# A change to a kernel

A Trainium2 kernel in raw Bass. Each change is traced through the code before it is run; then its result is given, and at the end why.

## The inputs

From the reference program:

~~~python
D_MODEL = 1024
BATCH = 1
SEQ = 256
DEPTH = 2
GRID_W = 64
HEAD_DIM = 64
NORM_EPS = 1e-6
RW_HEADS = 8
RW_DIM = RW_HEADS * HEAD_DIM
DECAY_RANK = 64
ICLR_RANK = 64
GATE_RANK = 128
RWKV_GN_EPS = 64e-5
RW_IN = 3 * RW_DIM + DECAY_RANK + ICLR_RANK + GATE_RANK
ATT_HEADS = 8
ATT_KV_HEADS = 2
ATT_DIM = ATT_HEADS * HEAD_DIM
ATT_KV_DIM = ATT_KV_HEADS * HEAD_DIM
ATT_IN = ATT_DIM + 2 * ATT_KV_DIM
Q_BLOCK = 128
ROPE_THETA = 10000.0
E_IN = RW_IN + ATT_IN
GLA_HEADS = 4
GLA_DK = D_MODEL // 2
GLA_DV = D_MODEL
GLA_DKH = GLA_DK // GLA_HEADS
GLA_DVH = GLA_DV // GLA_HEADS
GLA_GATE_RANK = 16
GLA_GATE_NORM = 16.0
GLA_CHUNK = 64
O_IN = 2 * GLA_DK + GLA_DV + GLA_GATE_RANK + GLA_DV
D_FF = 2816
N_EXPERTS = 8
TOP_K = 2
D_FF_EXPERT = 3584
MOE_BLOCK = 128
N_EVEN = (DEPTH + 1) // 2
N_ODD = DEPTH // 2
kernel_name = 'hybrid_rwkv7_gqa_gla_moe_encoder'
~~~

The reference program's inputs, by name, type and shape:

~~~text
x: float32 [1, 256, 1024]
e_norm1: float32 [1, 1024]
e_w_in: float32 [1, 1024, 2560]
e_shift_mu: float32 [1, 1792]
e_w0_f: float32 [1, 512]
e_w_up_f: float32 [1, 64, 512]
e_w0_b: float32 [1, 512]
e_w_up_b: float32 [1, 64, 512]
e_a0_f: float32 [1, 512]
e_a_up_f: float32 [1, 64, 512]
e_a0_b: float32 [1, 512]
e_a_up_b: float32 [1, 64, 512]
e_g_up: float32 [1, 128, 512]
e_k_k: float32 [1, 512]
e_k_a: float32 [1, 512]
e_r_k: float32 [1, 512]
e_gn_w: float32 [1, 512]
e_gn_b: float32 [1, 512]
e_q_norm: float32 [1, 64]
e_k_norm: float32 [1, 64]
e_w_out: float32 [1, 1024, 1024]
e_norm2: float32 [1, 1024]
e_ffn_gate: float32 [1, 1024, 2816]
e_ffn_up: float32 [1, 1024, 2816]
e_ffn_down: float32 [1, 2816, 1024]
o_norm1: float32 [1, 1024]
o_w_in: float32 [1, 1024, 3088]
o_gate_up_f: float32 [1, 16, 512]
o_gate_bias_f: float32 [1, 512]
o_gate_up_b: float32 [1, 16, 512]
o_gate_bias_b: float32 [1, 512]
o_out_norm: float32 [1, 256]
o_w_out: float32 [1, 1024, 1024]
o_norm2: float32 [1, 1024]
o_router: float32 [1, 1024, 8]
o_exp_gate: float32 [1, 8, 1024, 3584]
o_exp_up: float32 [1, 8, 1024, 3584]
o_exp_down: float32 [1, 8, 3584, 1024]
~~~

## The kernel

This version passes the check below. Parts that the changes do not touch are left out, as marked.

~~~python
import concourse.bass as bass
from concourse import mybir
from contextlib import ExitStack
import numpy as np
D, S = 1024, 256
P = 128
KT = D // P
TT = S // P
HD = 64
RW = 512
RT = RW // P
C = 64
NCH = S // C
RW_IN = 3 * RW + 64 + 64 + 128
ATT = 512
FF = 2816
FT = FF // P
E = 8
FE = 3584
FET = FE // P
CAP = 96
PASSES = -(-S // CAP)
GH = 4
GRANK = 16
RING = 4
GROUP = 3
# ... lines 27 to 30 left out
G_IN0 = 0
N_IN0 = 7
G_OUT0 = G_IN0 + N_IN0
N_OUT0 = 3
G_FFN = G_OUT0 + N_OUT0
G_IN1 = G_FFN + FT
N_IN1 = 8
G_OUT1 = G_IN1 + N_IN1
N_OUT1 = 3
G_MOE = G_OUT1 + N_OUT1
LEVELS = [1, 2, 4, 8, 16, 32]
def layout(parts):
    at, out = 0, {}
# ... lines 44 to 47 left out
CONST, N_CONST = layout(
# ... lines 49 to 57 left out
SMALL, N_SMALL = layout(
    [("up_f", RW), ("up_b", RW), ("g_up", RW), ("router", KT * E), ("w_gd", KT * GRANK)]
)
A_, R_, B_, K_ = 0, 2048, 4096, 6144
V_, GATE_, BONUS_, TEMP_ = 8192, 9216, 10240, 11264
# ... lines 63 to 68 left out
T_OUT0 = T_IN0 + 20
T_IN1 = T_OUT0 + KT
T_OUT1 = T_IN1 + 24
def program(nc, io):
    f32, i32, u32, f32r = mybir.dt.float32, mybir.dt.int32, mybir.dt.uint32, mybir.dt.float32r
# ... lines 74 to 76 left out
    mul, add, sub = ALU.mult, ALU.add, ALU.subtract
    ctx = ExitStack()
    def sb(name, shape, dt=f32):
        return ctx.enter_context(nc.sbuf_tensor(name, shape, dt))
    def sem(name):
        return ctx.enter_context(nc.semaphore(name))
    with ctx:
        ring = sb("ring", [P, RING, GROUP * D])
        xT = sb("xT", [P, KT, S])
        xn = sb("xn", [P, KT, S])
        const = sb("const", [P, N_CONST])
        param = sb("param", [P, N_PARAM])
        small = sb("small", [P, N_SMALL])
        rstd = sb("rstd", [P, S])
        scratch = nc.alloc_sbuf_tensor_at("scratch", [P, N_SCRATCH], f32, offset=TOP - 4 * N_SCRATCH)
        psum = ctx.enter_context(nc.psum_tensor("bank", [P, 8, 512], f32))
        ps = [psum[:, i] for i in range(8)]
        def cst(name):
            a, b = CONST[name]
            return const[:, a:b]
        def par(name, i=0):
            a = PARAM[name][0] + i
            return param[:, a:a + 1]
# ... lines 100 to 102 left out
        def area(at, *shape):
            n = int(np.prod(shape))
            v = scratch[:, at:at + n]
            if len(shape) == 1:
                return v
            names = "abcde"[:len(shape)]
            return v.rearrange(f"p ({' '.join(names)}) -> p {' '.join(names)}", **dict(zip(names, shape)))
        def two(b, n=2):
            return ps[b][:, :].rearrange("p (a b) -> p a b", a=n)
        def parts(name, at, shape):
            return tuple(nc.alloc_sbuf_tensor_at(f"{name}_{part}", [P] + shape, f32r, offset=TOP - 4 * (N_SCRATCH - a))
                         for part, a in zip(("high", "low"), at))
# ... lines 115 to 120 left out
        def split_product(out, left, right, start, stop, **flags):
            nc.tensor.matmul(out, left[0], right[0], start=start, stop=False, **flags)
            nc.tensor.matmul(out, left[0], right[1], start=False, stop=False, **flags)
            return nc.tensor.matmul(out, left[1], right[0], start=False, stop=stop, **flags)
# ... lines 125 to 129 left out
        tile_done = sem("tile_done")
        x_high_ready, x_split_ready = sem("x_high_ready"), sem("x_split_ready")
        dve_order, act_order = sem("dve_order"), sem("act_order")
        squares_ready, sum_ready, rstd_ready, xn_ready = (sem(n) for n in ("squares_ready", "sum_ready", "rstd_ready", "xn_ready"))
        dve_steps, act_steps = [0], [0]
        def dve_then(dve, instruction):
            instruction.then_inc(dve_order, 1)
            dve_steps[0] += 1
            dve.wait_ge(dve_order, dve_steps[0])
        def act_then(act, instruction):
            instruction.then_inc(act_order, 1)
            act_steps[0] += 1
            act.wait_ge(act_order, act_steps[0])
# ... lines 143 to 155 left out
        def load_ahead(sp, first, last):
            for g in range(first + RING, last + RING):
                load_group(sp, g, stream[g])
        def piece(v, slot, n):
            return v[:, slot, n * D:(n + 1) * D]
        def tile_parts(g, n):
            return tuple(piece(v, g % 2, n).rearrange("p (k n) -> p k n", k=KT) for v in w_split)
        def tile_pair(g):
            return tuple(v[:, g % 2, 0:2 * D].rearrange("p (k m n) -> p k m n", k=KT, m=2) for v in w_split)
        def split_high(act, g, free=None):
            act.wait_ge(slot_loaded[g % RING], 16 * (g // RING + 1))
            if free:
                act.wait_ge(tile_done, free)
            for n in range(GROUP):
                high_part(piece(w_split[0], g % 2, n), piece(ring, g % RING, n)).then_inc(back_high if n == 2 else front_high, 1)
        def split_low(dve, g):
            for n in range(GROUP):
                if n < 2:
                    dve.wait_ge(front_high, 2 * g + n + 1)
                else:
                    dve.wait_ge(back_high, g + 1)
                last = low_part(piece(w_split[1], g % 2, n), piece(ring, g % RING, n), piece(w_split[0], g % 2, n))
                if n:
                    last.then_inc(back_split if n == 2 else front_split, 1)
        def tile_ready(pe, g, n):
            pe.wait_ge(back_split if n == 2 else front_split, g + 1)
        def x_high(act, src, pairs=range(4), ready=None):
            for j in pairs:
                if ready:
                    ready(j)
                high_part(x_split[0][:, 2 * j:2 * j + 2], src[:, 2 * j:2 * j + 2]).then_inc(x_high_ready, 1)
        def x_low(dve, m, src, pairs=range(4), before=0):
            for i, j in enumerate(pairs):
                dve.wait_ge(x_high_ready, 4 * m + before + i + 1)
                two_tiles = slice(2 * j, 2 * j + 2)
                low_part(x_split[1][:, two_tiles], src[:, two_tiles], x_split[0][:, two_tiles]).then_inc(x_split_ready, 1)
        def x_parts(k):
            return tuple(v[:, k] for v in x_split)
# ... lines 194 to 230 left out
        gate, bonus = area(GATE_, RT, S), area(BONUS_, RT, S)
# ... lines 232 to 238 left out
        v_tok, mix = sb("v_tok", [P, TT, P]), sb("mix", [P, 2, 14])
        shift_sums = [area(BONUS_ + 8, 2, S), area(TEMP_ + 2560, 2, S)]
        yT = xn
        probs = xn[:, 0:4].rearrange("p (u q) s -> p u q s", u=2)
        def slot_area(i, at, *shape):
            v = ring[:, i, at:at + int(np.prod(shape))]
            if len(shape) == 1:
                return v
            names = "abc"[:len(shape)]
            return v.rearrange(f"p ({' '.join(names)}) -> p {' '.join(names)}", **dict(zip(names, shape)))
# ... lines 249 to 255 left out
        factor = cols[:, 2].rearrange("p d t c -> p (d t c)")[:, 0:24].rearrange("p (s d t) -> p s d t", s=3, d=2)
# ... lines 257 to 262 left out
        def halves(v, n):
            return v[:, 2 * n:2 * n + 2]
# ... lines 265 to 279 left out
        with nc.Block(no_gpsimd_drain=True) as block:
            @block.sync
            def _(sp):
                for t in range(TT):
                    sp.dma_start(x_tok[:, t], io["x"][t * P:(t + 1) * P, :]).then_inc(x_loaded, 16)
                first = CONST["cos"][0]
                sp.dma_start(const[:, 0:first], io["const"][:, 0:first]).then_inc(consts_loaded, 16)
                sp.dma_start(param[:, :], io["param"]).then_inc(consts_loaded, 16)
                for g in range(N_IN0):
                    load_group(sp, g, stream[g])
                    if g == 1:
                        sp.dma_start(const[:, first:], io["const"][:, first:]).then_inc(rest_loaded, 16)
                        sp.dma_start(small[:, :], io["small"]).then_inc(rest_loaded, 16)
# ... lines 293 to 367 left out
                    nc.tensor.matmul(ps[4 + n][:, 0:b - a], cst("headsum"), sq_qk[:, a:b], start=True, stop=True).then_inc(qk_sum_ready, 1)
# ... lines 369 to 394 left out
                            last = nc.tensor.matmul(ps[bank][:, :], cst("headsum"), halves(kk_sq, n), start=True, stop=True)
# ... lines 396 to 410 left out
                    nc.tensor.matmul(ps[n][:, :], cst("headsum"), halves(bonus, n), start=True, stop=True).then_inc(bonus_sum, 1)
# ... lines 412 to 542 left out
            def _(dve):
# ... lines 544 to 678 left out
                for n in range(2):
                    dve.wait_ge(bonus_sum, n + 1)
                    dve_then(dve, nc.vector.tensor_tensor(halves(bonus, n), two(n), halves(v_in, n), mul))
        def tile8(at):
            return area(at, 8, C)
        slots = []
        for q in range(2):
            at = TEMP_ + q * 8 * 512
# ... lines 687 to 694 stand in the diff
                 "y_taken", "s_ready", "state_ready")
        (grams_ready, grams_taken_dve, grams_taken_act, w_ready, w_copied, u_ready, u_copied, y_ready, y_taken, s_ready,
         state_ready) = (sem(n) for n in names)
        level_done = [sem(f"level_done{q}") for q in range(2)]
        zx_ready = [sem(f"zx_ready{q}") for q in range(2)]
        step_ready = [sem(f"step_ready{q}") for q in range(2)]
        steps_set = sem("steps_set")
        def both(name):
            return cst(name).rearrange("p (d n) -> p d n", d=2).unsqueeze(2).to_broadcast([P, 2, RT, C])
        def dirs(v):
            return v.rearrange("p (d t) n -> p d t n", d=2)
        def bank8(b):
            return ps[b][:, :].rearrange("p (a n) -> p a n", n=C)
        def gram_groups(s):
            return 8 * min(s, 2) + 7 * max(s - 2, 0)
        def act_groups(s):
            return 4 * min(s, 2) + 3 * max(s - 2, 0)
        def turned_v(s, p, d, t):
            if s < 2:
                return slots[s]["Vt"][p, RT * d + t]
            return slots[NCH - 1 - s]["Vt"][p, RT * (1 - d) + t]
# ... lines 716 to 726 stand in the diff
                    c = s if d == 0 else NCH - 1 - s
                    return v[HD * h:HD * (h + 1), d, t, c * C:(c + 1) * C]
                def v_chunk(s, d, t, h):
                    c = s if d == 0 else NCH - 1 - s
                    return v_in[HD * h:HD * (h + 1), t, c * C:(c + 1) * C]
                def grams(s):
                    a_and_r = area(A_, 2, 2, RT, S)
                    def wait_for_bank(dve_count, act_count):
                        if s % 2:
                            if dve_count:
                                pe.wait_ge(grams_taken_dve, 4 * (s - 1) + dve_count)
                            if act_count:
                                pe.wait_ge(grams_taken_act, act_groups(s - 1) + act_count)
# ... lines 740 to 744 left out
                    for bank, left, dve_count, act_count in ((1, B, (2, 2), 1), (3, K, (3, 4), 0)):
                        for d in range(2):
                            wait_for_bank(dve_count[d], act_count)
                            c = s if d == 0 else NCH - 1 - s
                            for t in range(RT):
                                for h in range(2):
                                    rows = slice(HD * h, HD * (h + 1))
# ... lines 752 to 761 left out
                def rows(n, d, h):
                    h = (h + n * d) % 2
                    return slice(HD * h, HD * (h + 1))
                def level(n, q):
                    step, zx, end = slots[q]["steps"][n], slots[q]["ZX"], n == len(LEVELS) - 1
# ... lines 767 to 786 left out
                def recur(s):
# ... lines 788 to 795 left out
                        last = nc.tensor.matmul(bank8(2)[p, j], o["AK"][p, j], turned_v(s, p, d, t), start=(s == 0), stop=True)
# ... lines 797 to 800 left out
                        last = nc.tensor.matmul(bank8(3)[p, j], o["ZX"][p, j, C:], W[p, j], start=True, stop=True)
# ... lines 802 to 806 left out
                            nc.tensor.matmul(bank8(1)[p, j], o["Bt"][p, j], U[p, j], start=True, stop=False)
                            last = nc.tensor.matmul(bank8(1)[p, j], o["Kt"][p, j], turned_v(s, p, d, t), start=False, stop=True)
                        last.then_inc(s_ready, 1)
                    if s:
                        pe.wait_ge(y_taken, s)
# ... lines 812 to 815 left out
                        nc.tensor.matmul(bank8(0)[p, j], U[p, j], o["RB"][p, j], start=(s == 0), stop=False)
                        last = nc.tensor.matmul(bank8(0)[p, j], turned_v(s, p, d, t), o["RK"][p, j], start=False, stop=True)
                    last.then_inc(y_ready, 1)
                for s in range(0, NCH, 2):
                    if s:
                        pe.wait_ge(y_taken, s)
                        pe.wait_ge(state_ready, s)
                    grams(s)
                    grams(s + 1)
# ... lines 825 to 1015 stand in the diff
                    for m in range(2):
                        for k in range(KT):
                            if first and m == 0 and k % 2 == 0:
                                pe.wait_ge(x_split_ready, 4 * 2 + k // 2 + 1)
                            last = split_product(ps[PAIR_BANK[j % 4]][:, m * S:(m + 1) * S], (w[0][:, k, m], w[1][:, k, m]),
                                                 (x_gain[0][:, k], x_gain[1][:, k]), k == 0, k == KT - 1)
                        if first and m == 0:
                            norm_sum(pe, 1, squares1)
                    last.then_inc(pair_done, 1)
                def down(t, j, end=False):
                    w = tile_parts(G_FFN + j, 2)
                    pe.wait_ge(back_split, t + (G_FFN + 1))
                    pe.wait_ge(hidden_ready, t + 1)
# ... lines 1029 to 1044 left out
                for j, (kind, first, _) in enumerate(fills):
# ... lines 1046 to 1065 left out
                    else:
                        for i in range(first, first + (1 if kind == "q" else 2)):
# ... lines 1068 to 1073 left out
                            last.then_inc(tile_done, 1)
                    if j == 1:
# ... lines 1076 to 1078 left out
                        last.then_inc(scale_turned, 1)
                    if 1 <= j <= 4:
                        pe.wait_ge(low1_copied, 1)
                        pe.wait_ge(gates_loaded, 16)
                        if j >= 3:
                            pe.wait_ge(z_copied, 2 * (j - 2))
                        d, n = (j - 1) // 2, (j - 1) % 2
                        for h in (2 * n, 2 * n + 1):
                            last = nc.tensor.matmul(ps[5 + n][:, (h % 2) * S:(h % 2 + 1) * S],
                                                    gate_up[:, d * RW + h * P:d * RW + (h + 1) * P], low1[0:GRANK, :], start=True, stop=True)
# ... lines 1089 to 1095 stand in the diff
                def pair_high(j, i=0):
                    g = G_FFN + j
                    act.wait_ge(slot_loaded[g % RING], i * 16 + 16 * (g // RING + 1))
                    for n in range(2):
                        high_part(piece(w_split[0], g % 2, n), piece(ring, g % RING, n)).then_inc(front_high, 1)
                def down_high(j):
                    g = G_FFN + j
                    high_part(piece(w_split[0], g % 2, 2), piece(ring, g % RING, 2)).then_inc(back_high, 1)
                def hidden(t, j):
                    act.wait_ge(scaled_ready, t + 1)
                    nc.scalar.activation(silu_f[:, j % 2], scaled_f[:, j % 2, 0], ACT.Silu).then_inc(silu_ready, 1)
                    act.wait_ge(product_done, t + 1)
                    high_part(hidden_split[0][:, j % 2], hidden_f[:, j % 2]).then_inc(hidden_high, 1)
                act.wait_ge(tile_done, T_OUT0 + 2 * GROUP)
# ... lines 1110 to 1137 left out
                def z_copy(m):
                    d, n = m // 2, m % 2
                    act.wait_ge(z_ready, m + 1)
                    for h in (2 * n, 2 * n + 1):
                        nc.scalar.activation(G[:, d, h], ps[5 + n][:, (h % 2) * S:(h % 2 + 1) * S], ACT.Identity,
                                             bias=par("bias_b" if d else "bias_f", h)).then_inc(z_copied, 1)
                split = 2
                for j, (kind, first, i) in enumerate(fills):
# ... lines 1146 to 1149 left out
                    if kind == "v":
                        act.wait_ge(tile_done, T_IN1 + end)
                        for t in range(TT):
                            last = nc.scalar.activation(v1[:, t, i * S:(i + 1) * S], ps[j % 4][:, t * S:(t + 1) * S], ACT.Copy,
                                                        scale=token_scale[:, t:t + 1])
                        last.then_inc(v1_copied, 1)
                    elif kind == "gate":
                        act.wait_ge(proj1_copied, 7 + i)
# ... lines 1158 to 1160 left out
                    if j == 6:
                        act.wait_ge(abs_ready, 1)
                        act_then(act, nc.scalar.activation(run8, run8, ACT.Exp))
                        nc.scalar.activation(run8, run8, ACT.Ln, bias=par("one")).then_inc(log_ready, 1)
                    if j == 9:
                        act.wait_ge(run1_ready, 3)
                        for out, src, s in ((Q1[:, 0], run1[:, 0], GS), (K1[:, 0], run1[:, 0], -GS), (Q1[:, 1], G[:, 1], -GS),
                                            (K1[:, 1], G[:, 1], GS)):
                            nc.scalar.activation(flat(out), flat(src), ACT.Exp, scale=s).then_inc(scales1_ready, 1)
# ... lines 1170 to 1176 stand in the diff
                add_out(dve, 1, tile_done, T_OUT0 + 4)
                gained_low(dve, 1, "e_norm2", x_gain, 8)
                add_out(dve, 2, tile_done, T_OUT0 + 6)
                def pair_low(t, j):
                    g = G_FFN + j
                    for n in range(2):
                        dve.wait_ge(front_high, t * 2 + (2 * G_FFN + n + 1))
                        last = low_part(piece(w_split[1], g % 2, n), piece(ring, g % RING, n), piece(w_split[0], g % 2, n))
                    last.then_inc(front_split, 1)
                def down_low(t, j):
                    g = G_FFN + j
                    dve.wait_ge(back_high, t + (G_FFN + 1))
                    low_part(piece(w_split[1], g % 2, 2), piece(ring, g % RING, 2), piece(w_split[0], g % 2, 2)).then_inc(back_split, 1)
                def hidden(t, j):
                    dve.wait_ge(pair_done, t + 1)
# ... lines 1192 to 1294 left out
        with nc.Block(no_gpsimd_drain=True) as block:
# ... lines 1296 to 1662 left out
                    nc.vector.tensor_tensor(place[:, t, experts], cst("slots").unsqueeze(1).to_broadcast([P, n, CAP]),
                                            rank_p[:, t, experts].unsqueeze(2).to_broadcast([P, n, CAP]), ALU.is_equal).then_inc(placed, 1)
# ... lines 1665 to 1727 left out
        with nc.Block(no_gpsimd_drain=True) as block:
            @block.sync
            def _(sp):
                load_ahead(sp, G_OUT1, G_MOE)
                load_front(sp, RING, G_MOE + RING, G_MOE + 1)
                load_front(sp, RING + 1, G_MOE + RING + 1, G_MOE + 2)
                load_back(sp, RING, G_MOE + RING, G_MOE + 1)
                all_passes(sp, moe_loads)
# ... lines 1736 to 1752 left out
                nc.tensor.matmul(ps[5][:, 0:E], cst("before"), chosen[:, 0], start=True, stop=True)
                nc.tensor.matmul(ps[5][:, E:2 * E], cst("ones"), chosen[:, 0], start=True, stop=False)
                nc.tensor.matmul(ps[5][:, E:2 * E], cst("before"), chosen[:, 1], start=False, stop=True)
# ... lines 1756 to 1760 left out
            def _(act):
                split_high(act, G_OUT1 + 1)
                split_high(act, G_OUT1 + 2, T_OUT1 + 3)
                act.wait_ge(tile_done, T_OUT1 + 2 * GROUP)
                for n in range(2):
                    front_high_part(act, G_MOE, n, 0)
                back_high_part(act, G_MOE, 0)
                for n in range(4):
                    act.wait_ge(res_turned, n + 1)
                    act_then(act, nc.scalar.activation(x_res[:, n % 2, (n // 2) * 512:(n // 2 + 1) * 512], ps[n][:, :], ACT.Copy))
                for t in range(TT):
                    act_then(act, nc.scalar.activation(token_sq, x_res[:, t], ACT.Square, accum_out=token_rstd[:, 0, t:t + 1]))
                act_then(act, nc.scalar.activation(token_rstd[:, 1], token_rstd[:, 0], ACT.Ln, scale=1.0 / D, bias=par("eps")))
                nc.scalar.activation(token_rstd[:, 1], token_rstd[:, 1], ACT.Exp, scale=-0.5).then_inc(token_rstd_ready, 1)
                act.wait_ge(gap_ready, 1)
                nc.scalar.activation(gap[:, 1], gap[:, 0], ACT.Exp).then_inc(gap_exp, 1)
                for n in range(2):
                    front_high_part(act, G_MOE + 1, n, 0)
                all_passes(act, moe_activations)
# ... lines 1780 to 1829 left out
        with nc.Block(no_gpsimd_drain=True) as block:
            @block.sync
            def _(sp):
                for t in range(TT):
                    sp.dma_start(io["out"][t * P:(t + 1) * P, :], x_res[:, t]).then_inc(stored, 16)
                sp.wait_ge(stored, 32)
# ... lines 1836 to 1902 left out
    small = np.zeros((P, N_SMALL), np.float32)
# ... lines 1904 to 1932 left out
    io = {n: nc.dram_tensor(f"in_{n}", a.shape, mybir.dt.float32, kind="ExternalInput").ap() for n, a in arrays.items()}
# ... lines 1934 to 1937 left out
~~~

## The check

Each version is built for the chip and then run in the instruction-level simulator with its race detector on. The run must end, and the outputs must be finite and agree with the reference within bounds. A version can fail by a data race, a semaphore race, a deadlock, NaN or inf, wrong values, a read of memory that it has not written, or a refusal by the build. The simulator fills memory that was never written with NaN and refuses most reads of bytes that still belong to an earlier tile.

## Change 1, to the kernel above

~~~diff
--- before.py
+++ after.py
@@ -687,8 +687,8 @@
             slots.append({n: tile8(at + 512 * j) for j, n in enumerate(("AK", "RB", "RK", "Bt", "Kt", "Vt"))})
             slots[q]["ZX"] = area(at + 6 * 512, 8, 2 * C)
             slots[q]["steps"] = [tile8(TEMP_ + 8192 + 512 * (2 * n + q)) for n in range(len(LEVELS))]
-        state = [tile8(TEMP_ + 14336), tile8(TEMP_ + 14848)]
-        W, U = tile8(TEMP_ + 15360), tile8(TEMP_ + 15872)
+        state = [slot_area(2, at, 8, C) for at in (0, 512)]
+        W, U = slot_area(2, 1024, 8, C), slot_area(2, 1536, 8, C)
         yA = yT[:, 0:RT]
         SYSTEMS = [(d, t, h) for d in range(2) for t in range(RT) for h in range(2)]
         names = ("grams_ready", "grams_taken_dve", "grams_taken_act", "w_ready", "w_copied", "u_ready", "u_copied", "y_ready",
@@ -716,11 +716,66 @@
         def side_by_side(b):
             return ps[b][:, :].rearrange("p (t x n) -> p t x n", t=RT, x=2)
         eye = cst("ident64").unsqueeze(1).to_broadcast([P, 8, C])
+        y_sq, y_rstd = area(A_, RT, S), area(R_, RT, S)
+        (mean_ready, centred, var_ready, y_rstd_ready, gated) = (
+            sem(n) for n in ("mean_ready", "centred", "var_ready", "y_rstd_ready", "gated"))
+        out_added = sem("out_added")
+        def project_out(pe, first_group, first_tile, m):
+            for j in range(KT):
+                g, n = first_group + j // GROUP, j % GROUP
+                if n != 1:
+                    tile_ready(pe, g, n)
+                w = tile_parts(g, n)
+                for k in range(KT):
+                    if j == 0 and k % 2 == 0:
+                        pe.wait_ge(x_split_ready, 4 * m + k // 2 + 1)
+                    last = split_product(ps[j // 2][:, (j % 2) * S:(j % 2 + 1) * S], (w[0][:, k], w[1][:, k]), x_parts(k), k == 0, k == KT - 1)
+                last.then_inc(tile_done, 1)
+        def add_out(dve, j, added, count):
+            dve.wait_ge(added, count)
+            x = xT[:, 2 * j:2 * j + 2]
+            nc.vector.tensor_tensor(x, x, two(j), add).then_inc(out_added, 1)
+        PAIR_BANK = [4, 5, 6, 7]
+        squares1 = area(0, KT, S)
+        silu_f, hidden_f, scaled_f = area(2048, 2, S), area(2048 + 2 * S, 2, S), area(10240, 2, 2, S)
+        x_gain = parts("x_gain", (6144, 8192), [KT, S])
+        both_rstd = rstd[:, :].unsqueeze(1).to_broadcast([P, 2, S])
+        hidden_split = parts("hidden", (4096, 4096 + 2 * S), [2, S])
+        (acc_zero, pair_done, scaled_ready, silu_ready, product_done, hidden_high, hidden_ready, down_done, acc_done) = (
+            sem(n) for n in ("acc_zero", "pair_done", "scaled_ready", "silu_ready", "product_done", "hidden_high", "hidden_ready", "down_done",
+                             "acc_done"))
+        q1, k1 = area(0, GH, S), area(1024, GH, S)
+        v1 = area(2048, TT, D)
+        swish = area(4096, KT, S)
+        G = area(6144, 2, GH, S)
+        run1 = area(8192, 2, GH, S)
+        squares2 = area(10240, KT, S)
+        reset1, low1 = area(12288, GH * S), area(13312, S)
+        down_gain, token_scale = area(14336, KT * GRANK), area(14336 + KT * GRANK, TT)
+        gate_up = small[0:GRANK, 0:2 * RW]
+        (gates_loaded, low1_ready, proj1_copied, v1_copied, low1_copied, z_ready, z_copied, scale_turned, down_gain_ready) = (
+            sem(n) for n in ("gates_loaded", "low1_ready", "proj1_copied", "v1_copied", "low1_copied", "z_ready", "z_copied", "scale_turned",
+                             "down_gain_ready"))
+        Q1, K1 = area(10240, 2, GH, S), area(12288, 2, GH, S)
+        G8, run8 = area(6144, 2 * GH * S), area(8192, 2 * GH * S)
+        GS = 1.0 / 16
+        abs_ready, log_ready, run1_ready, scales1_ready, qk1_ready = (
+            sem(n) for n in ("abs_ready", "log_ready", "run1_ready", "scales1_ready", "qk1_ready"))
+        fills = []
+        for i in range(4):
+            fills += [("v", 3 * i, i), ("q", 3 * i + 2, i)]
+        fills += [("k", 12 + 2 * i, i) for i in range(2)] + [("gate", 16 + 2 * i, i) for i in range(4)]
+        def out1_fill(j):
+            return (v1_copied, j // 2 + 1) if j in (0, 2, 4, 6) else (proj1_copied, {1: 1, 3: 2, 5: 3, 7: 4, 8: 5, 9: 6}[j])
         with nc.Block(no_gpsimd_drain=True) as block:
             @block.sync
             def _(sp):
                 for g in range(G_OUT0, G_OUT0 + N_OUT0):
                     load_group(sp, g, stream[g])
+                sp.wait_ge(y_taken, NCH)
+                load_ahead(sp, G_IN0 + N_IN0 - 1, G_FFN + FT)
+                sp.dma_start(gate_up, io["gate_up"]).then_inc(gates_loaded, 16)
+                load_ahead(sp, G_FFN + FT, G_OUT1)
             @block.tensor
             def _(pe):
                 def chunk(v, s, d, t, h):
@@ -825,191 +880,38 @@
                     levels(s)
                     recur(s)
                     recur(s + 1)
-            @block.scalar
-            def _(act):
-                for s in range(0, NCH, 2):
-                    for q in range(2):
-                        o = slots[q]
-                        nc.scalar.activation(o["ZX"][:, :, C:], eye, ACT.Copy)
-                        for n, (name, bank) in enumerate((("MT", 1), ("Bt", 5), ("Kt", 6), ("Vt", 7))):
-                            if name == "Vt" and s + q >= 2:
-                                continue
-                            act.wait_ge(grams_ready, gram_groups(s + q) + bank + 1)
-                            if name == "MT":
-                                act.wait_ge(grams_ready, gram_groups(s + q) + 3)
-                                for d in range(2):
-                                    last = nc.scalar.activation(o["ZX"][:, RT * d:RT * (d + 1), 0:C], side_by_side(1 + d)[:, :, 0], ACT.Copy)
-                            else:
-                                last = nc.scalar.activation(o[name], bank8(bank), ACT.Copy)
-                            last.then_inc(grams_taken_act, 1)
-                    for n in range(len(LEVELS)):
-                        for q in range(2):
-                            zx = slots[q]["ZX"].rearrange("p (d t) n -> p d t n", d=2)
-                            src = psum[:, 4 * q:4 * q + 2].rearrange("p d (t n) -> p d t n", n=2 * C)
-                            a = C if n == len(LEVELS) - 1 else 0
-                            act.wait_ge(level_done[q], len(LEVELS) * (s // 2) + n + 1)
-                            nc.scalar.activation(zx[:, :, :, a:], src[:, :, :, a:], ACT.Copy).then_inc(zx_ready[q], 1)
-                    for r in (s, s + 1):
-                        act.wait_ge(w_ready, r + 1)
-                        nc.scalar.activation(W, bank8(2), ACT.Copy).then_inc(w_copied, 1)
-                        act.wait_ge(u_ready, r + 1)
-                        nc.scalar.activation(U, bank8(3), ACT.Copy).then_inc(u_copied, 1)
-            @block.vector
-            def _(dve):
-                def y_out(s):
-                    dve.wait_ge(y_ready, s + 1)
-                    for d, c in ((0, s), (1, NCH - 1 - s)):
-                        out, src = yA[:, :, c * C:(c + 1) * C], bank8(0)[:, RT * d:RT * (d + 1)]
-                        if s < 2:
-                            last = nc.vector.tensor_copy(out, src)
-                        else:
-                            last = nc.vector.tensor_tensor(out, out, src, add)
-                    last.then_inc(y_taken, 1)
-                def unit_steps(n):
-                    for q in range(2):
-                        nc.vector.tensor_copy(slots[q]["steps"][n], eye).then_inc(steps_set, 1)
-                def set_step(n, q, src):
-                    return nc.vector.copy_predicated(dirs(slots[q]["steps"][n]), both(f"level{LEVELS[n]}").bitcast(u32), src)
-                unit_steps(0)
-                for s in range(0, NCH, 2):
-                    for q in range(2):
-                        o = slots[q]
-                        base = gram_groups(s + q)
-                        dve.wait_ge(grams_ready, base + 1)
-                        if s == 0:
-                            dve.wait_ge(steps_set, q + 1)
-                        set_step(0, q, dirs(bank8(0))).then_inc(step_ready[q], 1)
-                        dve.wait_ge(step_ready[q], len(LEVELS) * (s // 2) + 1)
-                        nc.vector.memset(area(TEMP_ + 16384, 1), 0.0).then_inc(grams_taken_dve, 1)
-                        def masked(name, bank, x, mask, d):
-                            m = cst(mask)[:, d * C:(d + 1) * C].unsqueeze(1).to_broadcast([P, RT, C])
-                            return nc.vector.tensor_tensor(o[name][:, RT * d:RT * (d + 1)], side_by_side(bank + d)[:, :, x], m, mul)
-                        dve.wait_ge(grams_taken_act, act_groups(s + q) + 1)
-                        for d in range(2):
-                            last = masked("RB", 1, 1, "read", d)
-                        last.then_inc(grams_taken_dve, 1)
-                        for d in range(2):
-                            dve.wait_ge(grams_ready, base + 4 + d)
-                            masked("AK", 3, 0, "strict", d)
-                            masked("RK", 3, 1, "read", d).then_inc(grams_taken_dve, 1)
-                    if s == 0:
-                        unit_steps(1)
-                    for n in range(1, len(LEVELS)):
-                        for q in range(2):
-                            dve.wait_ge(level_done[q], len(LEVELS) * (s // 2) + n)
-                            if s == 0:
-                                dve.wait_ge(steps_set, 2 * n + q + 1)
-                            set_step(n, q, psum[:, 4 * q + 2:4 * q + 4, 0:RT * C].rearrange("p d (t n) -> p d t n", n=C))\
-                                .then_inc(step_ready[q], 1)
-                        if s == 0 and n < len(LEVELS) - 1:
-                            unit_steps(n + 1)
-                    for r in (s, s + 1):
-                        if r < NCH - 1:
-                            dve.wait_ge(s_ready, r + 1)
-                            scale = factor[:, r].rearrange("p d t -> p (d t)").unsqueeze(2).to_broadcast([P, 8, C])
-                            new = state[(r + 1) % 2]
-                            if r == 0:
-                                nc.vector.tensor_tensor(new, bank8(1), scale, mul).then_inc(state_ready, 1)
-                            else:
-                                dve_then(dve, nc.vector.tensor_tensor(new, bank8(1), state[r % 2], add))
-                                nc.vector.tensor_tensor(new, new, scale, mul).then_inc(state_ready, 1)
-                        y_out(r)
-        y_sq, y_rstd = area(A_, RT, S), area(R_, RT, S)
-        (mean_ready, centred, var_ready, y_rstd_ready, gated) = (
-            sem(n) for n in ("mean_ready", "centred", "var_ready", "y_rstd_ready", "gated"))
-        with nc.Block(no_gpsimd_drain=True) as block:
-            @block.tensor
-            def _(pe):
-                for n in range(2):
-                    nc.tensor.matmul(ps[n][:, :], cst("headsum"), halves(yA, n), start=True, stop=True).then_inc(mean_ready, 1)
-                for n in range(2):
-                    pe.wait_ge(centred, n + 1)
-                    nc.tensor.matmul(ps[2 + n][:, :], cst("headsum"), halves(y_sq, n), start=True, stop=True).then_inc(var_ready, 1)
-            @block.scalar
-            def _(act):
-                split_high(act, G_OUT0)
-                x_high(act, yT, (2, 3))
-                for n in range(2):
-                    act.wait_ge(var_ready, n + 1)
-                    act_then(act, nc.scalar.activation(halves(y_rstd, n), two(2 + n), ACT.Ln, scale=1.0 / HD, bias=par("gn_eps")))
-                for n in range(2):
-                    nc.scalar.activation(halves(y_rstd, n), halves(y_rstd, n), ACT.Exp, scale=-0.5).then_inc(y_rstd_ready, 1)
-                x_high(act, yT, (0, 1), lambda j: act.wait_ge(gated, j + 1))
-            @block.vector
-            def _(dve):
-                for n in range(2):
-                    dve.wait_ge(mean_ready, n + 1)
-                    dve_then(dve, nc.vector.scalar_tensor_tensor(halves(yA, n), two(n), -1.0 / HD, halves(yA, n), mul, add))
-                    nc.vector.tensor_tensor(halves(y_sq, n), halves(yA, n), halves(yA, n), mul).then_inc(centred, 1)
-                split_low(dve, G_OUT0)
-                x_low(dve, 1, yT, (2, 3))
-                for n in range(2):
-                    dve.wait_ge(y_rstd_ready, n + 1)
-                    y = halves(yA, n)
-                    dve_then(dve, nc.vector.tensor_tensor(y, y, halves(y_rstd, n), mul))
-                    for i in (2 * n, 2 * n + 1):
-                        dve_then(dve, nc.vector.tensor_scalar(yA[:, i], yA[:, i], par("gn_w", i), par("gn_b", i), mul, add))
-                    dve_then(dve, nc.vector.tensor_tensor(y, y, halves(bonus, n), add))
-                    nc.vector.tensor_tensor(y, y, halves(gate, n), mul).then_inc(gated, 1)
-                for n in range(2):
-                    x_low(dve, 1, yT, (n,), 2 + n)
-        out_added = sem("out_added")
-        def project_out(pe, first_group, first_tile, m):
-            for j in range(KT):
-                g, n = first_group + j // GROUP, j % GROUP
-                if n != 1:
-                    tile_ready(pe, g, n)
-                w = tile_parts(g, n)
-                for k in range(KT):
-                    if j == 0 and k % 2 == 0:
-                        pe.wait_ge(x_split_ready, 4 * m + k // 2 + 1)
-                    last = split_product(ps[j // 2][:, (j % 2) * S:(j % 2 + 1) * S], (w[0][:, k], w[1][:, k]), x_parts(k), k == 0, k == KT - 1)
-                last.then_inc(tile_done, 1)
-        def add_out(dve, j, added, count):
-            dve.wait_ge(added, count)
-            x = xT[:, 2 * j:2 * j + 2]
-            nc.vector.tensor_tensor(x, x, two(j), add).then_inc(out_added, 1)
-        PAIR_BANK = [4, 5, 6, 7]
-        squares1 = area(0, KT, S)
-        silu_f, hidden_f, scaled_f = area(2048, 2, S), area(2048 + 2 * S, 2, S), area(10240, 2, 2, S)
-        x_gain = parts("x_gain", (6144, 8192), [KT, S])
-        both_rstd = rstd[:, :].unsqueeze(1).to_broadcast([P, 2, S])
-        hidden_split = parts("hidden", (4096, 4096 + 2 * S), [2, S])
-        (acc_zero, pair_done, scaled_ready, silu_ready, product_done, hidden_high, hidden_ready, down_done, acc_done) = (
-            sem(n) for n in ("acc_zero", "pair_done", "scaled_ready", "silu_ready", "product_done", "hidden_high", "hidden_ready", "down_done",
-                             "acc_done"))
-        q1, k1 = area(0, GH, S), area(1024, GH, S)
-        v1 = area(2048, TT, D)
-        swish = area(4096, KT, S)
-        G = area(6144, 2, GH, S)
-        run1 = area(8192, 2, GH, S)
-        squares2 = area(10240, KT, S)
-        reset1, low1 = area(12288, GH * S), area(13312, S)
-        down_gain, token_scale = area(14336, KT * GRANK), area(14336 + KT * GRANK, TT)
-        gate_up = small[0:GRANK, 0:2 * RW]
-        (gates_loaded, low1_ready, proj1_copied, v1_copied, low1_copied, z_ready, z_copied, scale_turned, down_gain_ready) = (
-            sem(n) for n in ("gates_loaded", "low1_ready", "proj1_copied", "v1_copied", "low1_copied", "z_ready", "z_copied", "scale_turned",
-                             "down_gain_ready"))
-        Q1, K1 = area(10240, 2, GH, S), area(12288, 2, GH, S)
-        G8, run8 = area(6144, 2 * GH * S), area(8192, 2 * GH * S)
-        GS = 1.0 / 16
-        abs_ready, log_ready, run1_ready, scales1_ready, qk1_ready = (
-            sem(n) for n in ("abs_ready", "log_ready", "run1_ready", "scales1_ready", "qk1_ready"))
-        fills = []
-        for i in range(4):
-            fills += [("v", 3 * i, i), ("q", 3 * i + 2, i)]
-        fills += [("k", 12 + 2 * i, i) for i in range(2)] + [("gate", 16 + 2 * i, i) for i in range(4)]
-        def out1_fill(j):
-            return (v1_copied, j // 2 + 1) if j in (0, 2, 4, 6) else (proj1_copied, {1: 1, 3: 2, 5: 3, 7: 4, 8: 5, 9: 6}[j])
-        with nc.Block(no_gpsimd_drain=True) as block:
-            @block.sync
-            def _(sp):
-                load_ahead(sp, G_IN0 + N_IN0 - 1, G_FFN + FT)
-                sp.dma_start(gate_up, io["gate_up"]).then_inc(gates_loaded, 16)
-                load_ahead(sp, G_FFN + FT, G_OUT1)
-            @block.tensor
-            def _(pe):
-                project_out(pe, G_OUT0, T_OUT0, 1)
+                for n in range(2):
+                    if n == 0:
+                        pe.wait_ge(y_taken, NCH)
+                    nc.tensor.matmul(ps[4 + n][:, :], cst("headsum"), halves(yA, n), start=True, stop=True).then_inc(mean_ready, 1)
+                def out0_rows(j, rows, first, last):
+                    g, n = G_OUT0 + j // GROUP, j % GROUP
+                    w = tile_parts(g, n)
+                    for k in rows:
+                        done = split_product(ps[j // 2][:, (j % 2) * S:(j % 2 + 1) * S], (w[0][:, k], w[1][:, k]), x_parts(k),
+                                             first and k == rows[0], last and k == rows[-1], skip_group_check=True)
+                    if last:
+                        done.then_inc(tile_done, 1)
+                ATT_ROWS, RW_ROWS = range(RT, KT), range(RT)
+                for j in range(2 * GROUP):
+                    if j % GROUP != 1:
+                        tile_ready(pe, G_OUT0 + j // GROUP, j % GROUP)
+                    for rows in (range(4, 6), range(6, 8)) if j == 0 else (ATT_ROWS,):
+                        if j == 0:
+                            pe.wait_ge(x_split_ready, 4 + rows[0] // 2 - 1)
+                        out0_rows(j, rows, rows[0] == 4, False)
+                    if j < 2:
+                        pe.wait_ge(centred, j + 1)
+                        nc.tensor.matmul(ps[6 + j][:, :], cst("headsum"), halves(y_sq, j), start=True, stop=True).then_inc(var_ready, 1)
+                for j in range(2 * GROUP):
+                    for rows in (range(0, 2), range(2, 4)) if j == 0 else (RW_ROWS,):
+                        if j == 0:
+                            pe.wait_ge(x_split_ready, 4 + rows[0] // 2 + 3)
+                        out0_rows(j, rows, False, rows[-1] == 3)
+                for j in range(2 * GROUP, KT):
+                    if j % GROUP != 1:
+                        tile_ready(pe, G_OUT0 + j // GROUP, j % GROUP)
+                    out0_rows(j, range(KT), True, True)
                 def pair(t, j, first=False):
                     w = tile_pair(G_FFN + j)
                     pe.wait_ge(front_split, t + (G_FFN + 1))
@@ -1089,7 +991,43 @@
                         last.then_inc(z_ready, 1)
             @block.scalar
             def _(act):
-                split_high(act, G_OUT0 + 1)
+                for s in range(0, NCH, 2):
+                    for q in range(2):
+                        o = slots[q]
+                        nc.scalar.activation(o["ZX"][:, :, C:], eye, ACT.Copy)
+                        for n, (name, bank) in enumerate((("MT", 1), ("Bt", 5), ("Kt", 6), ("Vt", 7))):
+                            if name == "Vt" and s + q >= 2:
+                                continue
+                            act.wait_ge(grams_ready, gram_groups(s + q) + bank + 1)
+                            if name == "MT":
+                                act.wait_ge(grams_ready, gram_groups(s + q) + 3)
+                                for d in range(2):
+                                    last = nc.scalar.activation(o["ZX"][:, RT * d:RT * (d + 1), 0:C], side_by_side(1 + d)[:, :, 0], ACT.Copy)
+                            else:
+                                last = nc.scalar.activation(o[name], bank8(bank), ACT.Copy)
+                            last.then_inc(grams_taken_act, 1)
+                    for n in range(len(LEVELS)):
+                        for q in range(2):
+                            zx = slots[q]["ZX"].rearrange("p (d t) n -> p d t n", d=2)
+                            src = psum[:, 4 * q:4 * q + 2].rearrange("p d (t n) -> p d t n", n=2 * C)
+                            a = C if n == len(LEVELS) - 1 else 0
+                            act.wait_ge(level_done[q], len(LEVELS) * (s // 2) + n + 1)
+                            nc.scalar.activation(zx[:, :, :, a:], src[:, :, :, a:], ACT.Copy).then_inc(zx_ready[q], 1)
+                    for r in (s, s + 1):
+                        act.wait_ge(w_ready, r + 1)
+                        nc.scalar.activation(W, bank8(2), ACT.Copy).then_inc(w_copied, 1)
+                        act.wait_ge(u_ready, r + 1)
+                        nc.scalar.activation(U, bank8(3), ACT.Copy).then_inc(u_copied, 1)
+                        if r >= 2:
+                            split_high(act, G_OUT0 + r - 2)
+                act.wait_ge(y_ready, NCH)
+                x_high(act, yT, (2, 3))
+                for n in range(2):
+                    act.wait_ge(var_ready, n + 1)
+                    act_then(act, nc.scalar.activation(halves(y_rstd, n), two(6 + n), ACT.Ln, scale=1.0 / HD, bias=par("gn_eps")))
+                for n in range(2):
+                    nc.scalar.activation(halves(y_rstd, n), halves(y_rstd, n), ACT.Exp, scale=-0.5).then_inc(y_rstd_ready, 1)
+                x_high(act, yT, (0, 1), lambda j: act.wait_ge(gated, j + 1))
                 gained_high(act, 0, "e_norm2", x_gain, squares1, 0)
                 split_high(act, G_OUT0 + 2, T_OUT0 + 3)
                 gained_high(act, 1, "e_norm2", x_gain, squares1, 0)
@@ -1170,7 +1108,91 @@
                         nc.scalar.activation(factor, factor, ACT.Exp, scale=GS).then_inc(scales1_ready, 1)
             @block.vector
             def _(dve):
+                def y_out(s):
+                    dve.wait_ge(y_ready, s + 1)
+                    for d, c in ((0, s), (1, NCH - 1 - s)):
+                        out, src = yA[:, :, c * C:(c + 1) * C], bank8(0)[:, RT * d:RT * (d + 1)]
+                        if s < 2:
+                            last = nc.vector.tensor_copy(out, src)
+                        else:
+                            last = nc.vector.tensor_tensor(out, out, src, add)
+                    last.then_inc(y_taken, 1)
+                def unit_steps(n):
+                    for q in range(2):
+                        nc.vector.tensor_copy(slots[q]["steps"][n], eye).then_inc(steps_set, 1)
+                def set_step(n, q, src):
+                    return nc.vector.copy_predicated(dirs(slots[q]["steps"][n]), both(f"level{LEVELS[n]}").bitcast(u32), src)
+                unit_steps(0)
+                for s in range(0, NCH, 2):
+                    for q in range(2):
+                        o = slots[q]
+                        base = gram_groups(s + q)
+                        dve.wait_ge(grams_ready, base + 1)
+                        if s == 0:
+                            dve.wait_ge(steps_set, q + 1)
+                        set_step(0, q, dirs(bank8(0))).then_inc(step_ready[q], 1)
+                        dve.wait_ge(step_ready[q], len(LEVELS) * (s // 2) + 1)
+                        nc.vector.memset(area(TEMP_ + 16384, 1), 0.0).then_inc(grams_taken_dve, 1)
+                        def masked(name, bank, x, mask, d):
+                            m = cst(mask)[:, d * C:(d + 1) * C].unsqueeze(1).to_broadcast([P, RT, C])
+                            return nc.vector.tensor_tensor(o[name][:, RT * d:RT * (d + 1)], side_by_side(bank + d)[:, :, x], m, mul)
+                        dve.wait_ge(grams_taken_act, act_groups(s + q) + 1)
+                        for d in range(2):
+                            last = masked("RB", 1, 1, "read", d)
+                        last.then_inc(grams_taken_dve, 1)
+                        for d in range(2):
+                            dve.wait_ge(grams_ready, base + 4 + d)
+                            masked("AK", 3, 0, "strict", d)
+                            masked("RK", 3, 1, "read", d).then_inc(grams_taken_dve, 1)
+                    if s == 0:
+                        unit_steps(1)
+                    for n in range(1, len(LEVELS)):
+                        for q in range(2):
+                            dve.wait_ge(level_done[q], len(LEVELS) * (s // 2) + n)
+                            if s == 0:
+                                dve.wait_ge(steps_set, 2 * n + q + 1)
+                            set_step(n, q, psum[:, 4 * q + 2:4 * q + 4, 0:RT * C].rearrange("p d (t n) -> p d t n", n=C))\
+                                .then_inc(step_ready[q], 1)
+                        if s == 0 and n < len(LEVELS) - 1:
+                            unit_steps(n + 1)
+                    for r in (s, s + 1):
+                        if r < NCH - 1:
+                            dve.wait_ge(s_ready, r + 1)
+                            scale = factor[:, r].rearrange("p d t -> p (d t)").unsqueeze(2).to_broadcast([P, 8, C])
+                            new = state[(r + 1) % 2]
+                            if r == 0:
+                                nc.vector.tensor_tensor(new, bank8(1), scale, mul).then_inc(state_ready, 1)
+                            else:
+                                dve_then(dve, nc.vector.tensor_tensor(new, bank8(1), state[r % 2], add))
+                                nc.vector.tensor_tensor(new, new, scale, mul).then_inc(state_ready, 1)
+                        y_out(r)
+                        if r == 0:
+                            for i in range(RT):
+                                last = nc.vector.scalar_tensor_tensor(bonus[:, i], bonus[:, i], par("gn_b", i), gate[:, i], add, mul)
+                            dve_then(dve, last)
+                        if r == 1:
+                            for i in range(RT):
+                                last = nc.vector.tensor_scalar(gate[:, i], gate[:, i], par("gn_w", i), None, mul)
+                            dve_then(dve, last)
+                        if r == 2:
+                            split_low(dve, G_OUT0)
+                x_low(dve, 1, yT, (2,))
+                for n in range(2):
+                    dve.wait_ge(mean_ready, n + 1)
+                    dve_then(dve, nc.vector.scalar_tensor_tensor(halves(yA, n), two(4 + n), -1.0 / HD, halves(yA, n), mul, add))
+                    nc.vector.tensor_tensor(halves(y_sq, n), halves(yA, n), halves(yA, n), mul).then_inc(centred, 1)
+                    if n == 0:
+                        x_low(dve, 1, yT, (3,), 1)
+                for n in range(2):
+                    nc.vector.tensor_tensor(halves(yA, n), halves(yA, n), halves(gate, n), mul)
                 split_low(dve, G_OUT0 + 1)
+                for n in range(2):
+                    dve.wait_ge(y_rstd_ready, n + 1)
+                    y = halves(yA, n)
+                    dve_then(dve, nc.vector.tensor_tensor(y, y, halves(y_rstd, n), mul))
+                    nc.vector.tensor_tensor(y, y, halves(bonus, n), add).then_inc(gated, 1)
+                for n in range(2):
+                    x_low(dve, 1, yT, (n,), 2 + n)
                 add_out(dve, 0, tile_done, T_OUT0 + 2)
                 gained_low(dve, 0, "e_norm2", x_gain, 8)
                 split_low(dve, G_OUT0 + 2)
~~~

### Trace

1. Hunks in order.
   - Hunk 1: `state`, `W` and `U` move from scratch (`TEMP_ + 14336` onward) to `slot_area(2, ...)`, which is ring slot 2, columns 0 to 2047.
   - Hunk 2: the definitions move up. The recurrence block also becomes the output-projection and FFN block. SP adds `sp.wait_ge(y_taken, NCH)` before `load_ahead`.
   - Hunk 3: the separate group-norm block and the `project_out` call go. PE now runs means into banks 4 and 5, variances into banks 6 and 7, and `out0_rows` into banks 0 to 3, with rows split into `ATT_ROWS` (k 4..7) and `RW_ROWS` (k 0..3).
   - Hunk 4: ACT runs the recurrence, then `split_high` of groups 7 and 8 at r = 2 and 3, then `x_high` and the rstd work.
   - Hunk 5: DVE runs the recurrence. It folds `gn_b` and `gn_w` into `bonus` and `gate`, and multiplies `yA` by `gate` early.

2. Ring slot 2. G_OUT0 = 7, so groups 7, 8 and 9 use slots 3, 0 and 1. The next user of slot 2 is group 10, because `load_ahead(sp, 6, 32)` starts at g = 10. Can its DMA overwrite `U` while PE reads it? The last `U` read is the y matmul at s = 3, ahead of `last.then_inc(y_ready, 1)`. DVE raises `y_taken` to 4 after that, and SP waits for 4. PE matmuls complete in program order, as the Trainium skill's TensorE page states, so earlier reads of `W` and `state` are covered too. The last state write, at r = 2, has been consumed by s = 3. The old group 6 belongs to an earlier block. The size is 2048 of 3072 columns. This closes. Whether `cols` or other left-out views share slot 2 is not printed.

3. Scratch written early. At r = 2, ACT runs `split_high(act, G_OUT0)` into `w_split[0]` slot 1; at r = 3 it writes slot 0. The addresses of `w_split` and `x_split` are left out, so overlap with live `slots` cannot be decided here.

4. Split counts. Group 7 gives `front_high` 15 and 16, and `back_high` 8. DVE's `split_low(G_OUT0)` waits for exactly `2 * 7 + 1`, 16 and 8. It runs after `y_out(2)`, and ACT issues its part after the r = 2 U copy without needing `y_out(2)`. Group 8 is likewise raised at r = 3 on ACT and consumed after the means on DVE. No cycle appears.

5. x split counts. ACT issues `x_high` pairs 2 and 3, giving `x_high_ready` 5 and 6. DVE `x_low(dve, 1, yT, (2,))` waits for 5; `x_low(..., (3,), 1)` waits for 4 + 1 + 1 = 6. PE waits for `4 + rows[0] // 2 - 1`: rows 4 gives 5, rows 6 gives 6. Later rows 0 gives 7 and rows 2 gives 8, matched by `x_low(..., (n,), 2 + n)`. All targets are met.

6. Can PE and DVE wait on each other? The mean matmuls need `y_taken` 4. DVE centres half 0 on `mean_ready` 1, then does the pair 3 low part, then half 1. PE j = 0 waits for x split 5 and 6, which DVE supplies without waiting for PE's variance. Variance 0 needs `centred` 1, and variance 1 needs `centred` 2. `tile_ready` for j = 3 and j = 5 needs group 8's low part, which waits on no later PE step. Then `gated` waits on `y_rstd_ready`, which needs both variances. For j = 6, `tile_ready(9, 0)` needs `split_high(act, G_OUT0 + 2, T_OUT0 + 3)`: tile 3 is finished in the RW pass, before j = 6. No cycle.

7. Bank reuse. Means write banks 4 and 5, which the level copies last read at s = 2. Those reads precede the recurrence through `zx_ready`. `out0_rows` writes bank 0 after `y_taken` 4. Bank 1 was last read for the state at r = 2, before `y_out(3)` on DVE. Banks 2 and 3 were copied before the last y. Variances use banks 6 and 7, last read before the same recurrence. This closes.

8. Same-engine DVE read after write. `nc.vector.tensor_tensor(halves(yA, n), halves(yA, n), halves(gate, n), mul)` increments nothing. The next reader is `tensor_tensor(y, y, halves(y_rstd, n), mul)`. `y_rstd_ready` descends from `centred`, which precedes the gate product. `front_high` and `back_high` for group 8 were raised earlier by ACT. So no semaphore covers this pair; only the three `low_part` calls of `split_low` stand between. The Trainium skill's VectorE page measured stale reads for consecutive ops, and that one intervening op removed them. Values should be right, but a strict detector could object. This stays open as a possible race.

9. The folded algebra. Originally `((c * rstd) * w + b + bonus) * gate`. Now `bonus' = (bonus + b) * gate`, `gate' = gate * w`, and the result is `c * gate' * rstd + bonus'`. These are equal. `bonus'` reads the old gate at r = 0, before the r = 1 change. `y_sq` is formed from centred `yA` before the gate product. This closes.

10. Accumulation groups in `out0_rows`. The output is `ps[j // 2][:, (j % 2) * S:(j % 2 + 1) * S]`, 256 fp32 columns, so tiles j = 0 and j = 1 share bank 0 on all four quadrants. In the first pass the call is `out0_rows(j, rows, rows[0] == 4, False)`, so each j opens with `start=True` at k = 4 and no tile is finished.
   - j = 0: k = 4 starts columns 0:256; k = 5..7 accumulate; the group stays open.
   - j = 1: k = 4 has `start=True` on columns 256:512 of the same bank.

   The Trainium skill's PSUM page says a `first_mm` matmul clears the written bits of the whole 2 KiB bank on the quadrants written, leaving the data. So columns 0:256 lose their bits while holding j = 0's attention partial.

11. The second pass. For j = 0, rows `range(0, 2)` call `out0_rows(j, rows, False, ...)`, so k = 0 issues `split_product` with start False. Its first matmul, `left[0]` by `right[0]`, finds columns 0:256 with clear bits and overwrites. The contribution of k = 4..7 to j = 0 is gone; what remains is the sum over k = 0..3. For j = 1 nothing restarted bank 0 afterwards, so its bits are set and its sum is whole. The same holds in bank 1 (j = 2 lost, j = 3 kept) and bank 2 (j = 4 lost, j = 5 kept). j = 6 and 7 run all eight k in one go and are right.

12. Does anything rescue it? A zero fill would not hold the partial, and no copy of banks 0 to 2 lies between the passes. `skip_group_check=True` does not alter the bits. The old `project_out` ran all k of one tile before the next tile's start, so its restart hurt only finished data. The printed lines close in favour of the failure.

13. Effect. `add_out(dve, 0, ...)` adds `two(0)` into `xT`, so feature tiles 0, 2 and 4 lack the attention half of the projection. Every later stage and the output depend on `xT`. The data are finite.

14. Ranking. The lost partial sums in step 10 are certain on every schedule and leave the waits satisfied. The unguarded pair in step 8 would be reported earlier if the detector demands a semaphore despite the intervening ops; that is only possible. The forecast is a run that ends with finite, wrong outputs.

Verdict before the run: it gives wrong values (chance of passing: 5 in 100).

### Result

The version failed with a data race.

~~~text
RaceCondition: Single-core race (core 0)
READ(xn) without proper synchronization with prior op WRITE(xn) which is DVE instruction #250, but this READ is only synchronized with DVE instructions through #249.
Prior Instruction I-4856 : DVE TensorTensor out=[dt.float32@xn_set:[[2048, 128], [1, 512]]] in=[dt.float32@xn_set:[[2048, 128], [1, 512]], dt.float32@scratch_49_set+9216:[[31744, 128], [1, 512]]] op=AluOpType.mult 
Current Instruction I-4865 : DVE TensorTensor wait:S[y_rstd_ready]>=1 out=[dt.float32@xn_set:[[2048, 128], [1, 512]]] in=[dt.float32@xn_set:[[2048, 128], [1, 512]], dt.float32@scratch_49_set+2048:[[31744, 128], [1, 512]]] op=AluOpType.mult  update:S[dve_order]++1
~~~

## Trying a fix

Step 8 named this pair: I-4856, DVE #250, is the half 0 gate product; I-4865's `y_rstd_ready` wait covers DVE only through #249. Both products need `dve_then`. Steps 10 and 11 name a second fault: only even `j` may issue `start=True` in a shared bank.

~~~diff
--- before.py
+++ after.py
@@ -890,5 +890,5 @@
                     for k in rows:
                         done = split_product(ps[j // 2][:, (j % 2) * S:(j % 2 + 1) * S], (w[0][:, k], w[1][:, k]), x_parts(k),
-                                             first and k == rows[0], last and k == rows[-1], skip_group_check=True)
+                                             first and k == rows[0] and j % 2 == 0, last and k == rows[-1], skip_group_check=True)
                     if last:
                         done.then_inc(tile_done, 1)
@@ -1185,5 +1185,5 @@
                         x_low(dve, 1, yT, (3,), 1)
                 for n in range(2):
-                    nc.vector.tensor_tensor(halves(yA, n), halves(yA, n), halves(gate, n), mul)
+                    dve_then(dve, nc.vector.tensor_tensor(halves(yA, n), halves(yA, n), halves(gate, n), mul))
                 split_low(dve, G_OUT0 + 1)
                 for n in range(2):
~~~

Each gate product is now waited for through `dve_order`, with its count kept by `dve_then`. An even tile clears the bank's bits once; the odd tile's first matmul overwrites its clear columns, and the second pass adds to both halves. No other semaphore count changes. The remaining risk is a simulator that clears bits only under the output, or an overlap in the left-out layout of `w_split` and `x_split`; a pass is likelier than not. Chance of passing: 80 in 100.

The patched version passed the check.

The pass confirms that the race is cured; the patched version was not run on a chip. The `start` hunk was not tested alone, so the second fault is not proven. "Both products need `dve_then`" overstates: one wait after the last product would do. "Only even `j` may issue `start=True`" is too wide: tile 7 may start bank 3 once tile 6 has ended.

## Why change 1 failed

The rule comes from the message: a DVE read of `xn` needs proper synchronization with the DVE write before it. Before the change, the gate product was the last step on each half and carried `.then_inc(gated, 1)`, and the in-place steps ahead of it went through `dve_then`. The change moved it ahead of the `y_rstd` product and left it without an increment.

On a chip this pair is likely harmless. The VectorE page says the pipeline flush is no fence, but its measured stale reads vanished with one intervening DVE op, and here the other half's product and three `low_part` calls intervene. The page and the detector differ on that; AWS's compiler, per the page, also wants a semaphore.

The trace in hindsight. Step 8 quoted the exact pair and traced `y_rstd_ready` back to `centred`, but left it as "a possible race". It let intervening instructions stand in for a semaphore. Its list of them was also short: for half 0, the gate product of half 1 comes before the three `low_part` calls. Printed code argued otherwise: `dve_then` follows the dependent in-place DVE steps around it, including the next one on `y`, and the race detector was stated to be on. The missing increment is the same on every schedule.

Step 14 therefore ranked wrongly. A race is raised at the reading instruction, while the lost sums of steps 10 to 13 would show only when outputs are compared.

Those steps are consistent with the PSUM page's `first_mm` rule, though the failing run stopped at the race and shows no wrong values. The patched version does not have that fault: no odd tile issues a start any more, and in bank 3 tile 6 has ended before tile 7 opens.

To carry over. When a change adds or moves a DVE write that a later DVE instruction reads, check that the reader is ordered, by its own wait or an earlier one on DVE, after an increment on that write or on a later DVE compute instruction, or that an explicit drain on DVE stands between the two; other instructions in between do not by themselves satisfy this race detector, and a race stops the run before wrong sums are compared.
